# A change to a kernel

A Trainium2 kernel in Tile for eight cores. Each change is traced through the code before it is run; then its result is given, and at the end why.

## The reference

~~~python
import math, functools
import jax, jax.numpy as jnp
from jax import lax
import numpy as np
D_MODEL = 4096
BATCH = 1
SEQ = 256
DEPTH = 1
CHUNK = 64
LEFT_CHUNKS = 8
BAND = LEFT_CHUNKS + 1
ATT_WIDTH = D_MODEL // 2
CONV_WIDTH = D_MODEL - ATT_WIDTH
N_HEADS = 16
HEAD_DIM = ATT_WIDTH // N_HEADS
MAX_REL = 256
CONV_K = 31
PLE_DIM = 256
EPS = 1e-6
NEG_INF = -1e30
IN_COLS = 4 * ATT_WIDTH + 3 * CONV_WIDTH
kernel_name = "hymba_chunked_attn_conformer_conv_block"
def rms_norm(x, g):
    xf = x.astype(jnp.float32)
    y = xf * lax.rsqrt(jnp.mean(xf * xf, axis=-1, keepdims=True) + EPS)
    return (y * g.astype(jnp.float32)).astype(x.dtype)
def layer_norm(x, g, b):
    xf = x.astype(jnp.float32)
    mu = jnp.mean(xf, axis=-1, keepdims=True)
    xc = xf - mu
    var = jnp.mean(xc * xc, axis=-1, keepdims=True)
    y = xc * lax.rsqrt(var + EPS) * g.astype(jnp.float32) + b.astype(jnp.float32)
    return y.astype(x.dtype)
def rel_bias(table):
    i = np.arange(CHUNK)[:, None, None]
    j = np.arange(BAND)[None, :, None]
    k = np.arange(CHUNK)[None, None, :]
    dist = (LEFT_CHUNKS - j) * CHUNK + i - k
    idx = np.clip(dist, -MAX_REL, MAX_REL) + MAX_REL
    return table[:, idx].astype(jnp.float32)
def chunked_attention(q, k, v, table):
    B, T, H, Dh = q.shape
    NC = T // CHUNK
    qc = (q * (Dh ** -0.5)).reshape(B, NC, CHUNK, H, Dh)
    pad = ((0, 0), (LEFT_CHUNKS * CHUNK, 0), (0, 0), (0, 0))
    kc = jnp.pad(k, pad).reshape(B, NC + LEFT_CHUNKS, CHUNK, H, Dh)
    vc = jnp.pad(v, pad).reshape(B, NC + LEFT_CHUNKS, CHUNK, H, Dh)
    s = jnp.stack(
        [jnp.einsum('bcqhd,bckhd->bhcqk', qc, kc[:, j:j + NC],
                    preferred_element_type=jnp.float32) for j in range(BAND)],
        axis=4)
    s = s + rel_bias(table)[None, :, None]
    valid = (np.arange(NC)[:, None] - LEFT_CHUNKS + np.arange(BAND)[None, :]) >= 0
    s = jnp.where(valid[None, None, :, None, :, None], s, NEG_INF)
    pr = jax.nn.softmax(s.reshape(B, H, NC, CHUNK, BAND * CHUNK), axis=-1)
    pr = pr.reshape(B, H, NC, CHUNK, BAND, CHUNK).astype(v.dtype)
    o = functools.reduce(
        lambda acc, t: acc + t,
        [jnp.einsum('bhcqk,bckhd->bcqhd', pr[:, :, :, :, j], vc[:, j:j + NC]) for j in range(BAND)])
    return o.reshape(B, T, H * Dh)
def conv_module(a, g, w_dw, b_dw, ln_g, ln_b, w_pw, b_pw):
    u = a * jax.nn.sigmoid(g)
    u = jnp.pad(u, ((0, 0), (CONV_K - 1, 0), (0, 0)))
    u = lax.conv_general_dilated(
        u, w_dw[:, None, :], window_strides=(1,), padding='VALID',
        dimension_numbers=('NWC', 'WIO', 'NWC'),
        feature_group_count=CONV_WIDTH) + b_dw
    u = jax.nn.silu(layer_norm(u, ln_g, ln_b))
    return u @ w_pw + b_pw
def setup_float32(seed: int = 0) -> dict:
    key = jax.random.key(0)
    ks = jax.random.split(key, 20)
    n = jax.random.normal
    f = jnp.float32
    return {
        "x": n(ks[0], (BATCH, SEQ, D_MODEL), f),
        "p": n(ks[1], (DEPTH, BATCH, SEQ, PLE_DIM), f),
        "norm_in_g": 1.0 + 0.05 * n(ks[2], (DEPTH, D_MODEL), f),
        "w_in": n(ks[3], (DEPTH, D_MODEL, IN_COLS), f) * D_MODEL ** -0.5,
        "rel_table": 0.1 * n(ks[4], (DEPTH, N_HEADS, 2 * MAX_REL + 1), f),
        "w_dw": n(ks[5], (DEPTH, CONV_K, CONV_WIDTH), f) * CONV_K ** -0.5,
        "b_dw": 0.02 * n(ks[6], (DEPTH, CONV_WIDTH), f),
        "conv_ln_g": 1.0 + 0.05 * n(ks[7], (DEPTH, CONV_WIDTH), f),
        "conv_ln_b": 0.02 * n(ks[8], (DEPTH, CONV_WIDTH), f),
        "w_pw": n(ks[9], (DEPTH, CONV_WIDTH, CONV_WIDTH), f) * CONV_WIDTH ** -0.5,
        "b_pw": 0.02 * n(ks[10], (DEPTH, CONV_WIDTH), f),
        "attn_out_g": 1.0 + 0.05 * n(ks[11], (DEPTH, ATT_WIDTH), f),
        "conv_out_g": 1.0 + 0.05 * n(ks[12], (DEPTH, CONV_WIDTH), f),
        "w_out": n(ks[13], (DEPTH, D_MODEL, D_MODEL), f) * D_MODEL ** -0.5,
        "ple_norm_g": 1.0 + 0.05 * n(ks[14], (DEPTH, D_MODEL), f),
        "w_ple_gate": n(ks[15], (DEPTH, D_MODEL, D_MODEL), f) * D_MODEL ** -0.5,
        "b_ple_gate": 0.02 * n(ks[16], (DEPTH, D_MODEL), f),
        "w_ple": n(ks[17], (DEPTH, PLE_DIM, D_MODEL), f) * PLE_DIM ** -0.5,
        "final_g": 1.0 + 0.05 * n(ks[18], (D_MODEL,), f),
    }
def reference_float32(x, p, norm_in_g, w_in, rel_table, w_dw, b_dw, conv_ln_g, conv_ln_b,
              w_pw, b_pw, attn_out_g, conv_out_g, w_out, ple_norm_g, w_ple_gate,
              b_ple_gate, w_ple, final_g):
    B, T, _ = x.shape
    h = x
    for i in range(DEPTH):
        xn = rms_norm(h, norm_in_g[i])
        proj = xn @ w_in[i]
        q, k, v, z_a, a_c, g_c, z_c = jnp.split(
            proj, np.cumsum([ATT_WIDTH] * 4 + [CONV_WIDTH] * 2)[:6].tolist(), axis=-1)
        shp = (B, T, N_HEADS, HEAD_DIM)
        y_a = chunked_attention(q.reshape(shp), k.reshape(shp), v.reshape(shp), rel_table[i])
        y_a = rms_norm(y_a, attn_out_g[i]) * jax.nn.silu(z_a)
        y_c = conv_module(a_c, g_c, w_dw[i], b_dw[i], conv_ln_g[i], conv_ln_b[i], w_pw[i], b_pw[i])
        y_c = rms_norm(y_c, conv_out_g[i]) * jax.nn.silu(z_c)
        h = h + jnp.concatenate([y_a, y_c], axis=-1) @ w_out[i]
        gate = jax.nn.sigmoid(rms_norm(h, ple_norm_g[i]) @ w_ple_gate[i] + b_ple_gate[i])
        h = h + gate * (p[i] @ w_ple[i])
    return rms_norm(h, final_g)
_drawn_inputs = setup_float32
def setup_float32(seed=0):
    import zlib
    import numpy as np
    out = dict(_drawn_inputs(seed))
    spreads = {}
    factors = {'b_dw': 3.814,
     'conv_ln_g': 2.827,
     'conv_ln_b': 8.0,
     'b_pw': 5.087,
     'attn_out_g': 3.434,
     'conv_out_g': 3.451,
     'ple_norm_g': 27.21,
     'b_ple_gate': 64.0}
    for name, (base, spread) in spreads.items():
        noise = np.random.default_rng([zlib.crc32(name.encode()), seed]).standard_normal(out[name].shape)
        drawn = base * np.exp(spread * noise) if base else spread * noise
        out[name] = __import__('jax').numpy.asarray(drawn.astype(out[name].dtype))
    for name, factor in factors.items():
        out[name] = (out[name] * factor).astype(out[name].dtype)
    return out
def setup_inputs():
    return {k: jnp.asarray(v).astype(jnp.bfloat16) for k, v in setup_float32(0).items()}
def reference(**inputs):
    out = reference_float32(**{k: v.astype(jnp.float32) for k, v in inputs.items()})
    return jax.tree.map(lambda v: v.astype(jnp.bfloat16), out)
~~~

## The kernel

This version passes the check below.

~~~python
import concourse.bass as bass
import concourse.tile as tile
from concourse import mybir
from concourse.kernels.custom_comms.operand import DstId, remote_transfer
from concourse.libnrt import PhysicalAddress, get_dma_mask_from_physical, logical_to_physical_core_id
from concourse.masks import make_identity
BF = mybir.dt.bfloat16
F32 = mybir.dt.float32
AF = mybir.ActivationFunctionType
ALU = mybir.AluOpType
AX = mybir.AxisListType
ENG = mybir.EngineType
CORES = ("core_a", "core_b", "hbm")
EPS = 1e-6
NEG = -1e30
def input_shard_spec():
    return {
        "rel_table": (None, CORES, None),
        "w_dw": (None, None, CORES),
        "b_dw": (None, CORES),
        "conv_ln_g": (None, CORES),
        "conv_ln_b": (None, CORES),
        "w_pw": (None, None, CORES),
        "b_pw": (None, CORES),
        "attn_out_g": (None, CORES),
        "conv_out_g": (None, CORES),
        "w_out": (None, None, CORES),
        "ple_norm_g": (None, CORES),
        "w_ple_gate": (None, None, CORES),
        "b_ple_gate": (None, CORES),
        "w_ple": (None, None, CORES),
        "final_g": (CORES,),
    }
def kernel(tc: tile.TileContext, ins: dict, outs: list) -> None:
    nc = tc.nc
    out = outs[0]
    with (
        tc.sbuf_pool(name="const", bufs=1) as cp,
        tc.sbuf_pool(name="wgt", bufs=1) as wp,
        tc.sbuf_pool(name="work", bufs=1) as sb,
        tc.psum_pool(name="ps", bufs=1) as pp,
    ):
        _body(tc, nc, ins, out, cp, wp, sb, pp)
def _body(tc, nc, ins, out, cp, wp, sb, pp):
    x = ins["x"][0]
    w_in = ins["w_in"][0]
    pid = nc.sync.partition_id()
    half = pid % 2
    own0 = half * 1536 + 1024
    oth0 = half * (-1536) + 2560
    def ct(shape, dt, name):
        return cp.tile(shape, dt, name=name, tag=name)
    def wt(shape, dt, name, tag=None, bufs=1):
        return sb.tile(shape, dt, name=name, tag=tag or name, bufs=bufs)
    def acc(name):
        return pp.tile([128, 512], F32, name=name, tag="acc", bufs=5)
    def trp(shape, dt, name):
        return pp.tile(shape, dt, name=name, tag="tr", bufs=3)
    def wchunk(shape, name):
        return wp.tile(shape, BF, name=name, tag="w", bufs=19)
    st_all = ct([128, 8, 4], F32, "st_all")
    s_full = ct([128, 8, 514], BF, "s_all")
    s_all = s_full[:, :, 0:512]
    ya_full = ct([128, 8, 520], BF, "ya_all")
    ya_all = ya_full[:, :, 0:516]
    yc_full = ct([128, 8, 520], BF, "yc_all")
    yc_all = yc_full[:, :, 0:516]
    xo = [ct([128, 1024 + 4 * (c == 2)], BF, f"xo{c}") for c in range(3)]
    xr = [ct([128, 1024 + 4 * (c == 2)], BF, f"xr{c}") for c in range(3)]
    h1_all = ct([128, 8, 514], BF, "h1_all")
    h_all = [s_full, h1_all]
    o_all = [ya_full[:], yc_full[:]]
    with (
        tc.manual_schedule(engines={ENG.PE, ENG.SP, ENG.DVE, ENG.Activation, ENG.Pool}),
        tc.collective(
            replica_groups=[list(range(8))],
            shared_outs=[t[:] for t in (*xr, st_all, s_full, ya_full, yc_full, h1_all)],
            sems=12,
        ) as cc,
    ):
        def exchange(i, dst, src):
            inc = cc.remote_dma_broadcast_einops(
                dst[:].bitcast(mybir.dt.uint16) if dst.dtype == BF else dst[:], src[:].bitcast(mybir.dt.uint16) if src.dtype == BF else src[:], remote_sem=cc.sems[i], repeat="R p f -> S p R f"
            )
            cc.wait_inc(cc.sems[i], inc, acquire=[dst[:]])
        vec0 = ct([20, 128], BF, "vec0")
        warm = ct([128, 512], BF, "warm")
        nc.vector.memset(warm[:], 0.0)
        wps = acc("warm_ps")
        def warm_up(n):
            for _ in range(n):
                nc.tensor.matmul(wps[:], lhsT=warm[:, 0:128], rhs=warm[:], start=True, stop=True)
        warm_up(5)
        ident = ct([128, 128], BF, "ident")
        make_identity(nc, ident[:])
        xs, wa = [], []
        def load_x(ci):
            xc = wt([128, 2, 512], BF, f"xs{ci}", "xs", 4)
            for lo, hi in ((0, 256), (256, 512)) if ci == 0 else ((0, 512),):
                cols = slice(ci * 512 + lo, ci * 512 + hi) if ci < 2 else bass.ds(own0 + (ci - 2) * 512, 512)
                (nc.scalar if ci == 0 else nc.sync).dma_start(
                    out=xc[:, :, lo:hi], in_=x[:, cols].rearrange("(t p) k -> p t k", p=128))
                if ci == 0 and lo == 0:
                    nc.scalar.dma_start(out=vec0[0:8, :], in_=ins["norm_in_g"][0, 0:1024].rearrange("(a b) -> a b", b=128))
            xs.append(xc)
        def rows_of(ci):
            return ci * 512 if ci < 2 else own0 + (ci - 2) * 512 if ci < 5 else oth0 + (ci - 5) * 512
        def w_rows(ci, n, col):
            r = rows_of(ci)
            return w_in[slice(r, r + n) if ci < 2 else bass.ds(r, n), bass.ds(pid * 256 + col, 256)].rearrange("(c p) n -> p c n", p=128)
        def gate_dma(dma, behind):
            if behind is not None:
                tc.add_manual_dep(dma.ins, behind.ins.name, mybir.DependencyInfo(mybir.DependencyClass.Sync, mybir.DependencyReason.DATA),
                                  reason="the exchange goes first")
        def load_wa(ci, behind=None):
            wc = wchunk([128, 4, 512], f"wa{ci}")
            for g in range(2):
                gate_dma(nc.sync.dma_start(out=wc[:, :, g * 256:(g + 1) * 256], in_=w_rows(ci, 512, 8192 + 2048 * g)), None if g else behind)
            wa.append(wc)
        for ci in range(5):
            load_x(ci)
            load_wa(ci)
            if ci == 1:
                nc.sync.dma_start(out=vec0[8:20, :], in_=ins["norm_in_g"][0, bass.ds(own0, 1536)].rearrange("(a b) -> a b", b=128))
        omsg = [ct([128, 520], BF, f"omsg{t}") for t in range(2)]
        for m in omsg:
            nc.gpsimd.memset(m[:, 516:518].bitcast(F32), 0.0)
            nc.gpsimd.memset(m[:, 518:520].bitcast(F32), 4096 * EPS / 8)
        antid = ct([128, 128], BF, "antid")
        nc.gpsimd.memset(antid[:], 0.0)
        nc.gpsimd.affine_select(out=antid[:], in_=antid[:], compare_op=ALU.not_equal, fill=1.0,
                                base=-127, pattern=[[1, 128]], channel_multiplier=1)
        for t in (ya_full, yc_full):
            nc.gpsimd.memset(t[:, :, 516:520], 0.0)
        onesb = ct([128, 1], BF, "onesb")
        nc.vector.memset(onesb[:], 1.0)
        mhalf = ct([128, 2], F32, "mhalf")
        nc.vector.memset(mhalf[:], -0.5)
        vec1 = ct([78, 128], BF, "vec1")
        nc.gpsimd.dma_start(out=vec1[0:62, :], in_=ins["w_dw"][0].rearrange("k (j p) -> (k j) p", p=128))
        row = 62
        vrow = {}
        for nm in ("b_dw", "conv_ln_g", "conv_ln_b", "b_pw", "attn_out_g", "conv_out_g", "ple_norm_g"):
            n = ins[nm].shape[1] // 128
            nc.gpsimd.dma_start(out=vec1[row:row + n, :], in_=ins[nm][0].rearrange("(a b) -> a b", b=128))
            vrow[nm] = row
            row += n
        hank = [ct([128, 256], BF, f"hank{h}") for h in range(2)]
        for h in range(2):
            base = ins["rel_table"][0, h:h + 1, 129:385]
            ap = bass.AP(base.tensor, base.offset, [[1, 128], [1, 256]])
            nc.gpsimd.dma_start(out=hank[h][:], in_=ap)
        p_sb = ct([128, 2, 256], BF, "p_sb")
        nc.gpsimd.dma_start(out=p_sb[:], in_=ins["p"][0, 0].rearrange("(t p) k -> p t k", p=128))
        b_bc = ct([128, 512], BF, "b_bc")
        nc.gpsimd.dma_start(out=b_bc[:], in_=ins["b_ple_gate"][0:1, :].broadcast_to([128, 512]))
        gf_bc = ct([128, 512], BF, "gf_bc")
        nc.gpsimd.dma_start(out=gf_bc[:], in_=ins["final_g"][:].unsqueeze(0).broadcast_to([128, 512]))
        def load_in(name, base, behind=None, cs=range(4), tiles=None):
            tiles = [] if tiles is None else tiles
            for c in cs:
                t = wchunk([128, 8, 256], f"{name}{c}")
                for lo, ci in ((0, 4), (4, 5)) if c == 2 else ((0, 2 * c),):
                    n = 4 if c == 2 else 8
                    gate_dma(nc.sync.dma_start(out=t[:, lo:lo + n, :], in_=w_rows(ci, n * 128, base)), behind if c == cs[0] and lo == 0 else None)
                tiles.append(t)
            return lambda kt: tiles[kt // 8][:, kt % 8, :]
        def load_512(name, w, cs, behind=None):
            for c in cs:
                t = wchunk([128, 4, 512], f"{name}{c}")
                gate_dma(nc.sync.dma_start(out=t[:], in_=w[c * 512:(c + 1) * 512, :].rearrange("(c p) n -> p c n", p=128)), behind if c == cs[0] else None)
                big[name].append(t)
        big = {"wo": [], "wg": []}
        wo = lambda kt: big["wo"][kt // 4][:, kt % 4, :]
        wg = lambda kt: big["wg"][kt // 4][:, kt % 4, :]
        xT = [ct([128, 256], BF, f"xT{k}") for k in range(8)]
        for part in (xo, xr):
            xT += [part[k // 4][:, k % 4 * 256:(k % 4 + 1) * 256] for k in range(12)]
        ssq = ct([128, 2, 2], F32, "ssq")
        ssq_own = ct([128, 2, 3], F32, "ssq_own")
        gin = ct([128, 20], F32, "gin")
        def load_gin(lo, n):
            gin_ps = trp([128, 20], BF, f"gin_ps{lo}")
            nc.tensor.transpose(gin_ps[:, 0:lo + n], vec0[0:lo + n, :], ident[0:lo + n, 0:lo + n])
            nc.vector.tensor_copy(gin[:, lo:lo + n], gin_ps[:, lo:lo + n])
        def chip_of(arm):
            me = arm.logical % 8
            return me, [logical_to_physical_core_id(arm.logical - me + r, arm.node_id_4 & 1, trn_type="TRN2") for r in range(8)]
        def send_pair(c):
            u16 = mybir.dt.uint16
            for arm in tc.SwitchCoreId([ENG.Pool], n=256):
                me, chip = chip_of(arm)
                to = PhysicalAddress.from_phys(chip[me ^ 1])
                mask = get_dma_mask_from_physical(chip[me], chip[me ^ 1])
                assert mask == 0xffff
                cc.remote_dma_fused([remote_transfer(
                    dst_ids=[DstId(rid=to.rid, pnc=to.pnc)], dma_engine_mask=mask,
                    remote_sem=cc.sems[9 + c].sem, src=xo[c][:].bitcast(u16), dst=xr[c][:].bitcast(u16))])
            cc.wait_inc(cc.sems[9 + c], 16, acquire=[xr[c][:]])
        def xpose(kt):
            ci, q = kt // 4, kt % 4
            tp = trp([128, 256], BF, f"xtp{kt}")
            for t in range(2):
                nc.tensor.transpose(tp[:, t * 128:(t + 1) * 128], xs[ci][:, t, q * 128:(q + 1) * 128], ident[:])
            if kt in (0, 8):
                load_gin(kt, 12 if kt else 8)
            last = nc.vector.tensor_scalar(out=xT[kt][:] if kt < 8 else xT[kt], in0=tp[:], scalar1=gin[:, kt:kt + 1], scalar2=None, op0=ALU.mult)
            if q == 0:
                dst, at = (ssq, ci) if ci < 2 else (ssq_own, ci - 2)
                for t in range(2):
                    jk = wt([128, 512], BF, f"sqj{kt}_{t}", "sqj", 2)
                    nc.scalar.activation(jk[:], xs[ci][:, t, :], AF.Square, accum_out=dst[:, t, at:at + 1])
            if ci >= 2 and q == 3:
                if ci == 4:
                    last = nc.vector.tensor_reduce(out=xo[2][:, 1024:1028].bitcast(F32), in_=ssq_own[:], axis=AX.X, op=ALU.add)
                send_pair(ci - 2)
                load_wa(ci + 3, last)
        def rsqrt_cols(name, ssum, n, width=2):
            ms = wt([128, width], F32, name + "_ms")
            nc.vector.tensor_scalar(out=ms[:], in0=ssum, scalar1=1.0 / n, scalar2=EPS, op0=ALU.mult, op1=ALU.add)
            r = wt([128, width], F32, name)
            nc.gpsimd.tensor_tensor(out=r[:], in0=ms[:], in1=mhalf[:, 0:width], op=ALU.pow)
            return r
        def bcast_prep(name, r, w):
            r2 = wt([128, 2, w], BF, name + "_2")
            nc.vector.tensor_copy(r2[:, 0, :], r[:])
            nc.vector.tensor_tensor(out=r2[:, 1, :], in0=r[:], in1=r2[:, 0, :], op=ALU.subtract)
            wide = wt([128, 2 * w, 128], BF, name + "_w")
            nc.vector.tensor_copy(wide[:], r2[:].rearrange("p a b -> p (a b)").unsqueeze(2).broadcast_to([128, 2 * w, 128]))
            return wide
        def bcast_rows(ps, wide, w):
            for i in range(w):
                for part in range(2):
                    nc.tensor.matmul(ps[:, i * 128:(i + 1) * 128], lhsT=wide[:, part * w + i, :], rhs=ident[:],
                                     start=(part == 0), stop=(part == 1))
        w = {}
        XT = lambda k: xT[k][:] if k < 8 else xT[k]
        def break_loads():
            w["q"] = load_in("wq", 0)
            w["k"] = load_in("wk", 2048)
            w["v"] = load_in("wv", 4096)
            w["za"] = load_in("wza", 6144)
            w["zc"] = []
            load_in("wzc", 12288, None, range(2), w["zc"])
        ag = [acc(f"ag{i}") for i in range(4)]
        for kt in range(34):
            if kt < 20:
                xpose(kt)
            if kt == 20:
                break_loads()
            if kt < 2:
                warm_up(1)
            if kt == 31:
                sx = wt([128, 2], F32, "sx")
                nc.vector.tensor_reduce(out=sx[:], in_=ssq[:], axis=AX.X, op=ALU.add)
                for part in (xo, xr):
                    nc.vector.tensor_tensor(out=sx[:], in0=sx[:], in1=part[2][:, 1024:1028].bitcast(F32), op=ALU.add)
                rx = rsqrt_cols("rx", sx[:], 4096)
                rows_x = bcast_prep("rbx", rx, 2)
            k = kt - 2
            if k >= 0:
                for i in range(4):
                    nc.tensor.matmul(ag[i][:, 0:256], lhsT=wa[k // 4][:, k % 4, i * 128:(i + 1) * 128], rhs=XT(k),
                                     start=(k == 0), stop=(k == 31))
        wq, wk, wv, wza, wzc_t = w["q"], w["k"], w["v"], w["za"], w["zc"]
        for h in range(2):
            nc.gpsimd.memset(hank[h][0:64, 0:64], NEG)
        vec_ps = trp([128, 78], BF, "vec_ps")
        nc.tensor.transpose(vec_ps[:], vec1[:], ident[0:78, 0:78])
        vec = ct([128, 78], F32, "vec")
        nc.vector.tensor_copy(vec[:], vec_ps[:])
        hv = ct([128, 4], F32, "hv")
        r0 = vrow["conv_ln_g"]
        nc.vector.tensor_scalar(out=hv[:], in0=vec[:, r0:r0 + 4], scalar1=0.5, scalar2=None, op0=ALU.mult)
        def vcol(nm, j):
            return vec[:, vrow[nm] + j:vrow[nm] + j + 1]
        def proj_T(name, w, j, ps=None, kts=range(32)):
            ps = ps or acc(name)
            for kt in kts:
                nc.tensor.matmul(ps[:, 0:256], lhsT=w(kt)[:, j * 128:(j + 1) * 128], rhs=XT(kt), start=(kt == 0), stop=(kt == 31))
            return ps
        qT, kT, v = [], [], []
        q0 = proj_T("q0", wq, 0, kts=range(6))
        rb_ps = trp([128, 256], F32, "rb_ps")
        bcast_rows(rb_ps, rows_x, 2)
        rb = ct([128, 256], F32, "rb")
        nc.vector.tensor_copy(rb[:], rb_ps[:])
        upad = ct([128, 2, 286], F32, "upad")
        nc.gpsimd.memset(upad[:, :, 0:30], 0.0)
        for j in (1, 0):
            gh = wt([128, 256], F32, f"gh{j}", "f1", 5)
            nc.vector.scalar_tensor_tensor(out=gh[:], in0=ag[2 + j][:, 0:256], scalar=0.5, in1=rb[:], op0=ALU.mult, op1=ALU.mult)
            th = wt([128, 256], F32, f"gth{j}", "th", 2)
            nc.scalar.activation(th[:], gh[:], AF.Tanh)
            ah = wt([128, 256], F32, f"ah{j}", "f1", 5)
            nc.vector.scalar_tensor_tensor(out=ah[:], in0=ag[j][:, 0:256], scalar=0.5, in1=rb[:], op0=ALU.mult, op1=ALU.mult)
            nc.vector.scalar_tensor_tensor(out=upad[:, j, 30:286], in0=th[:], scalar=1.0, in1=ah[:], op0=ALU.add, op1=ALU.mult)
        cacc = ct([128, 2, 256], F32, "cacc")
        cpool = ct([128, 256], F32, "cpool")
        ub = ct([128, 2, 256], BF, "ub")
        usq = ct([128, 2, 256], BF, "usq")
        cextra = ct([128, 256], F32, "cextra")
        cpool2 = ct([128, 256], F32, "cpool2")
        chains = [(0, cacc[:, 0, :], list(range(16))), (1, cacc[:, 1, :], list(range(11))), (0, cextra[:], list(range(16, 31)))]
        taps = []
        for i in range(16):
            for j, dst, ks in chains:
                if i < len(ks):
                    taps.append((j, dst, ks[i], i == 0))
        def run_taps(n):
            for j, dst, k, first in [taps.pop(0) for _ in range(min(n, len(taps)))]:
                src = upad[:, j, k:k + 256]
                w = vec[:, 2 * k + j:2 * k + j + 1]
                if k == 0:
                    nc.vector.tensor_scalar(out=dst, in0=src, scalar1=w, scalar2=vcol("b_dw", j), op0=ALU.mult, op1=ALU.add)
                elif first:
                    nc.vector.tensor_scalar(out=dst, in0=src, scalar1=w, scalar2=None, op0=ALU.mult)
                else:
                    nc.vector.scalar_tensor_tensor(out=dst, in0=src, scalar=w, in1=dst, op0=ALU.mult, op1=ALU.add)
        for k in range(11, 31):
            dst = cpool2 if k % 2 else cpool
            pr = dst if k < 13 else wt([128, 256], F32, f"pr{k}", "pr", 3)
            nc.scalar.activation(pr[:], upad[:, 1, k:k + 256], AF.Copy, scale=vec[:, 2 * k + 1:2 * k + 2])
            if k >= 13:
                nc.gpsimd.tensor_tensor(out=dst[:], in0=dst[:], in1=pr[:], op=ALU.add)
        nc.gpsimd.tensor_tensor(out=cpool[:], in0=cpool[:], in1=cpool2[:], op=ALU.add)
        run_taps(5)
        for j in range(2):
            ps = proj_T(f"q{j}", wq, j, *((q0, range(6, 32)) if j == 0 else ()))
            t = ct([128, 256], BF, f"qT{j}")
            nc.vector.scalar_tensor_tensor(out=t[:], in0=ps[:, 0:256], scalar=128 ** -0.5, in1=rb[:], op0=ALU.mult, op1=ALU.mult)
            qT.append(t)
            run_taps(11)
        for j in range(2):
            ps = proj_T(f"k{j}", wk, j)
            t = ct([128, 256], BF, f"kT{j}")
            nc.vector.tensor_tensor(out=t[:], in0=ps[:, 0:256], in1=rb[:], op=ALU.mult)
            kT.append(t)
            run_taps(11)
        run_taps(100)
        nc.gpsimd.tensor_tensor(out=cacc[:, 1, :], in0=cacc[:, 1, :], in1=cpool[:], op=ALU.add)
        nc.scalar.copy(ub[:, 1, :], cacc[:, 1, :])
        nc.scalar.activation(usq[:, 1, :], cacc[:, 1, :], AF.Square)
        nc.vector.tensor_tensor(out=cacc[:, 0, :], in0=cacc[:, 0, :], in1=cextra[:], op=ALU.add)
        nc.vector.tensor_copy(ub[:, 0, :], cacc[:, 0, :])
        nc.scalar.activation(usq[:, 0, :], cacc[:, 0, :], AF.Square)
        def v_mm(t, ps, kts):
            for kt in kts:
                nc.tensor.matmul(ps[:, 0:256], lhsT=XT(kt)[:, t * 128:(t + 1) * 128], rhs=wv(kt), start=(kt == 0), stop=(kt == 31))
        def v_out(t, ps):
            vt = ct([128, 256], BF, f"v{t}")
            nc.scalar.activation(vt[:], ps[:, 0:256], AF.Copy, scale=rx[:, t:t + 1])
            v.append(vt)
        vps = [acc("v0"), acc("v1")]
        v_mm(0, vps[0], range(32))
        v_mm(1, vps[1], range(12))
        st_ps = trp([128, 4], F32, "st_ps")
        for t in range(2):
            for i, src in enumerate((ub, usq)):
                for j in range(2):
                    nc.tensor.matmul(st_ps[:, 2 * i + t:2 * i + t + 1], lhsT=src[:, j, t * 128:(t + 1) * 128], rhs=onesb[:],
                                     start=(j == 0), stop=(j == 1))
        st = ct([128, 4], F32, "st")
        stcopy = nc.vector.tensor_copy(st[:], st_ps[:])
        exchange(0, st_all, st)
        wzc = load_in("wzc", 12288, stcopy, range(2, 4), wzc_t)
        wpw_t = []
        for c in range(2):
            t = wchunk([128, 8, 256], f"wpw{c}")
            nc.sync.dma_start(out=t[:], in_=ins["w_pw"][0, c * 1024:(c + 1) * 1024, :].rearrange("(c p) n -> p c n", p=128))
            wpw_t.append(t)
        wpw = lambda kt: wpw_t[kt // 8][:, kt % 8, :]
        load_512("wo", ins["w_out"][0], range(4))
        v_mm(1, vps[1], range(12, 32))
        v_out(0, vps[0])
        v_out(1, vps[1])
        pT_ps = trp([128, 512], BF, "pT_ps")
        for c in range(2):
            for t in range(2):
                nc.tensor.transpose(pT_ps[:, c * 256 + t * 128:c * 256 + (t + 1) * 128], p_sb[:, t, c * 128:(c + 1) * 128], ident[:])
        pT = ct([128, 512], BF, "pT")
        nc.scalar.copy(pT[:], pT_ps[:])
        tot = wt([128, 4], F32, "lntot")
        nc.vector.tensor_reduce(out=tot[:], in_=st_all[:].rearrange("p r c -> p c r"), axis=AX.X, op=ALU.add)
        mean = wt([128, 2], F32, "lnmean")
        nc.vector.tensor_scalar(out=mean[:], in0=tot[:, 0:2], scalar1=1.0 / 2048, scalar2=None, op0=ALU.mult)
        nmsq = wt([128, 2], F32, "lnnmsq")
        nc.vector.scalar_tensor_tensor(out=nmsq[:], in0=mean[:], scalar=-2048.0, in1=mean[:], op0=ALU.mult, op1=ALU.mult)
        vs = wt([128, 2], F32, "lnvs")
        nc.vector.tensor_tensor(out=vs[:], in0=tot[:, 2:4], in1=nmsq[:], op=ALU.add)
        nc.vector.tensor_scalar(out=vs[:], in0=vs[:], scalar1=0.0, scalar2=None, op0=ALU.max)
        ms = wt([128, 2], F32, "rl_ms")
        nc.vector.tensor_scalar(out=ms[:], in0=vs[:], scalar1=1.0 / 2048, scalar2=EPS, op0=ALU.mult, op1=ALU.add)
        rl = wt([128, 4], F32, "rl")
        nc.gpsimd.tensor_tensor(out=rl[:, 0:2], in0=ms[:], in1=mhalf[:, 0:2], op=ALU.pow)
        nc.vector.scalar_tensor_tensor(out=rl[:, 2:4], in0=mean[:], scalar=-1.0, in1=rl[:, 0:2], op0=ALU.mult, op1=ALU.mult)
        rows_l = bcast_prep("rbl", rl, 4)
        P, sps, nms = {}, {}, {}
        for h in range(2):
            for t in range(2):
                n = 128 * (t + 1)
                sp = acc(f"s{h}{t}")
                nc.tensor.matmul(sp[:, 0:n], lhsT=qT[h][:, t * 128:(t + 1) * 128], rhs=kT[h][:, 0:n], start=True, stop=False)
                if t == 1:
                    nc.tensor.matmul(sp[:, 0:128], lhsT=hank[h][:, 128:256], rhs=antid[:], start=False, stop=False)
                nc.tensor.matmul(sp[:, n - 128:n], lhsT=hank[h][:, 0:128], rhs=antid[:], start=False, stop=True)
                nm = wt([128, 1], F32, f"nm{h}{t}", "nm", 4)
                nc.vector.tensor_reduce(out=nm[:], in_=sp[:, 0:n], axis=AX.X, op=ALU.max, negate=True)
                sps[h, t], nms[h, t] = sp, nm
        def softmax(h):
            for t in range(2):
                n = 128 * (t + 1)
                pe = wt([128, 256], BF, f"pe{h}{t}", "pe", 4)
                sm = wt([128, 1], F32, f"sm{h}{t}", "sm", 4)
                nc.scalar.activation(pe[:, 0:n], sps[h, t][:, 0:n], AF.Exp, bias=nms[h, t][:], accum_out=sm[:])
                rs = wt([128, 1], F32, f"rs{h}{t}", "rs", 4)
                nc.vector.reciprocal(rs[:], sm[:])
                pn = wt([128, 256], BF, f"pn{h}{t}", "pn", 4)
                nc.vector.tensor_scalar(out=pn[:, 0:n], in0=pe[:, 0:n], scalar1=rs[:], scalar2=None, op0=ALU.mult)
                P[h, t] = pn
        def gated_z(name, w, j, g):
            ps = proj_T(f"{name}{j}", w, j)
            zh = wt([128, 256], F32, f"{name}zh{j}", "f1", 5)
            nc.vector.scalar_tensor_tensor(out=zh[:], in0=ps[:, 0:256], scalar=0.5, in1=rb[:], op0=ALU.mult, op1=ALU.mult)
            th = wt([128, 256], F32, f"{name}th{j}", "th", 2)
            nc.scalar.activation(th[:], zh[:], AF.Tanh)
            zg = wt([128, 256], F32, f"{name}zg{j}", "f1", 5)
            nc.vector.tensor_scalar(out=zg[:], in0=zh[:], scalar1=vcol(g, j), scalar2=None, op0=ALU.mult)
            z = ct([128, 256], F32, f"{name}z{j}")
            nc.vector.scalar_tensor_tensor(out=z[:], in0=th[:], scalar=1.0, in1=zg[:], op0=ALU.add, op1=ALU.mult)
            return z
        def out_message(name, pairs, dst_all, slot, z, bias):
            msg = ct([128, 516], BF, f"msg_{name}")
            sq = wt([128, 512], BF, f"sq_{name}")
            for j, ps in enumerate(pairs):
                cs = slice(j * 256, (j + 1) * 256)
                if bias is None:
                    nc.scalar.activation(sq[:, cs], ps[:, 0:256], AF.Square)
                    nc.vector.tensor_tensor(out=msg[:, cs], in0=ps[:, 0:256], in1=z[j][:], op=ALU.mult)
                else:
                    nc.scalar.activation(sq[:, cs], ps[:, 0:256], AF.Square, bias=vcol(bias, j))
                    nc.vector.scalar_tensor_tensor(out=msg[:, cs], in0=ps[:, 0:256], scalar=vcol(bias, j), in1=z[j][:], op0=ALU.add, op1=ALU.mult)
            return msg, sq
        def send_message(name, msg, sq, dst_all, slot):
            sp = trp([128, 2], F32, f"sps_{name}")
            for t in range(2):
                for j in range(2):
                    nc.tensor.matmul(sp[:, t:t + 1], lhsT=sq[:, j * 256 + t * 128:j * 256 + (t + 1) * 128], rhs=onesb[:],
                                     start=(j == 0), stop=(j == 1))
            done = nc.vector.tensor_copy(msg[:, 512:516].bitcast(F32), sp[:])
            exchange(slot, dst_all, msg)
            return done
        softmax(0)
        softmax(1)
        za = [gated_z("za", wza, 0, "attn_out_g")]
        ln_ps = trp([128, 512], F32, "ln_ps")
        bcast_rows(ln_ps, rows_l, 4)
        PT = {}
        for h in range(2):
            tp = trp([128, 384], BF, f"ptp{h}")
            nc.tensor.transpose(tp[:, 0:128], P[h, 0][:, 0:128], ident[:])
            nc.tensor.transpose(tp[:, 128:256], P[h, 1][:, 0:128], ident[:])
            nc.tensor.transpose(tp[:, 256:384], P[h, 1][:, 128:256], ident[:])
            t_ = wt([128, 384], BF, f"pt{h}", "pt", 2)
            nc.scalar.copy(t_[:], tp[:])
            PT[h] = t_
        s_loc = ct([128, 512], BF, "s_loc")
        for j in range(2):
            un = wt([128, 256], F32, f"un{j}", "f1", 5)
            nc.vector.tensor_tensor(out=un[:], in0=cacc[:, j, :], in1=ln_ps[:, 0:256], op=ALU.mult)
            un2 = wt([128, 256], F32, f"uns{j}", "f1", 5)
            nc.vector.tensor_tensor(out=un2[:], in0=un[:], in1=ln_ps[:, 256:512], op=ALU.add)
            vh = wt([128, 256], F32, f"vh{j}", "f1", 5)
            nc.vector.tensor_scalar(out=vh[:], in0=un2[:], scalar1=hv[:, j:j + 1], scalar2=hv[:, 2 + j:3 + j], op0=ALU.mult, op1=ALU.add)
            th = wt([128, 256], F32, f"lth{j}", "th", 2)
            nc.scalar.activation(th[:], vh[:], AF.Tanh)
            sdone = nc.vector.scalar_tensor_tensor(out=s_loc[:, j * 256:(j + 1) * 256], in0=th[:], scalar=1.0, in1=vh[:], op0=ALU.add, op1=ALU.mult)
        exchange(1, s_all, s_loc)
        load_512("wo", ins["w_out"][0], range(4, 6), behind=sdone)
        za.append(gated_z("za", wza, 1, "attn_out_g"))
        O = []
        for h in range(2):
            ps = acc(f"o{h}")
            vh_ = [v[k][:, h * 128:(h + 1) * 128] for k in range(2)]
            nc.tensor.matmul(ps[:, 0:128], lhsT=vh_[0], rhs=PT[h][:, 0:128], start=True, stop=True)
            nc.tensor.matmul(ps[:, 128:256], lhsT=vh_[0], rhs=PT[h][:, 128:256], start=True, stop=False)
            nc.tensor.matmul(ps[:, 128:256], lhsT=vh_[1], rhs=PT[h][:, 256:384], start=False, stop=True)
            O.append(ps)
        amsg, asq = out_message("a", O, ya_all, 2, za, None)
        zc = [gated_z("zc", wzc, 0, "conv_out_g")]
        adone = send_message("a", amsg, asq, ya_all, 2)
        load_512("wo", ins["w_out"][0], range(6, 7), behind=adone)
        xloc = ct([128, 2, 512], BF, "xloc")
        nc.sync.dma_start(out=xloc[:], in_=x[:, bass.ds(pid * 512, 512)].rearrange("(t p) k -> p t k", p=128))
        load_512("wo", ins["w_out"][0], range(7, 8))
        wple = ct([128, 2, 512], BF, "wple")
        nc.sync.dma_start(out=wple[:], in_=ins["w_ple"][0].rearrange("(c p) n -> p c n", p=128))
        zc.append(gated_z("zc", wzc, 1, "conv_out_g"))
        C = []
        for j in range(2):
            ps = acc(f"pw{j}")
            for kt in range(16):
                nc.tensor.matmul(ps[:, 0:256], lhsT=wpw(kt)[:, j * 128:(j + 1) * 128], rhs=s_all[:, kt // 2, (kt % 2) * 256:(kt % 2 + 1) * 256],
                                 start=(kt == 0), stop=(kt == 15))
            C.append(ps)
        cmsg, csq = out_message("c", C, yc_all, 3, zc, "b_pw")
        def out_proj(name, src, t, k0, ps=None, kts=range(16)):
            ps = ps or acc(name)
            for kt in kts:
                o = (kt % 2) * 256 + t * 128
                nc.tensor.matmul(ps[:], lhsT=src[:, kt // 2, o:o + 128], rhs=wo(k0 + kt), start=(kt == 0), stop=(kt == 15))
            return ps
        def msg_rstd(name, src):
            s = wt([128, 2], F32, name + "_s")
            nc.vector.tensor_reduce(out=s[:], in_=src[:, :, 512:516].bitcast(F32).rearrange("p r c -> p c r"), axis=AX.X, op=ALU.add)
            return rsqrt_cols(name, s[:], 2048)
        ra = msg_rstd("ra", ya_all)
        PA0 = out_proj("pa0", ya_all, 0, 0, kts=range(4))
        cdone = send_message("c", cmsg, csq, yc_all, 3)
        load_512("wg", ins["w_ple_gate"][0], range(6), behind=cdone)
        out_proj("pa0", ya_all, 0, 0, PA0, range(4, 16))
        PA1 = out_proj("pa1", ya_all, 1, 0, kts=range(6))
        rc = msg_rstd("rc", yc_all)
        hb, hmsg = [], []
        def h_first(t, PA):
            t1 = wt([128, 512], F32, f"h1_{t}", "big", 4)
            nc.vector.scalar_tensor_tensor(out=t1[:], in0=PA[:], scalar=ra[:, t:t + 1], in1=xloc[:, t, :], op0=ALU.mult, op1=ALU.add)
            return t1
        def h_second(t, PC, t1):
            b = ct([128, 512], BF, f"hb{t}")
            nc.vector.scalar_tensor_tensor(out=b[:], in0=PC[:], scalar=rc[:, t:t + 1], in1=t1[:], op0=ALU.mult, op1=ALU.add)
            hb.append(b)
            m = ct([128, 514], BF, f"hmsg{t}")
            jk = wt([128, 512], BF, f"hj{t}", "sqj", 2)
            nc.scalar.activation(jk[:], b[:], AF.Square, accum_out=m[:, 512:514].bitcast(F32))
            hmsg.append(m)
        def h_send(t):
            tp = trp([128, 512], BF, f"htp{t}")
            for j in range(4):
                cs = slice(j * 128, (j + 1) * 128)
                nc.tensor.transpose(tp[:, cs], hb[t][:, cs], ident[:])
            for j in range(4):
                cs = slice(j * 128, (j + 1) * 128)
                last = nc.vector.tensor_scalar(out=hmsg[t][:, cs], in0=tp[:, cs], scalar1=vcol("ple_norm_g", j), scalar2=None, op0=ALU.mult)
            exchange(4 + t, h_all[t], hmsg[t])
            return last
        t10 = h_first(0, PA0)
        PC0 = out_proj("pc0", yc_all, 0, 16)
        h_second(0, PC0, t10)
        out_proj("pa1", ya_all, 1, 0, PA1, range(6, 10))
        hdone = h_send(0)
        load_512("wg", ins["w_ple_gate"][0], range(6, 8), behind=hdone)
        out_proj("pa1", ya_all, 1, 0, PA1, range(10, 16))
        t11 = h_first(1, PA1)
        PC1 = out_proj("pc1", yc_all, 1, 16)
        h_second(1, PC1, t11)
        ple = []
        for t in range(2):
            ps = acc(f"ple{t}")
            for c in range(2):
                nc.tensor.matmul(ps[:], lhsT=pT[:, c * 256 + t * 128:c * 256 + (t + 1) * 128], rhs=wple[:, c, :], start=(c == 0), stop=(c == 1))
            e = ct([128, 512], F32, f"ple{t}")
            nc.scalar.activation(e[:], ps[:], AF.Copy, scale=0.5)
            ple.append(e)
        def gate_mm(t, cs, ps, kts):
            for kt in kts:
                j = kt % 4
                nc.tensor.matmul(ps[:, 0:cs.stop - cs.start], lhsT=h_all[t][:, kt // 4, j * 128:(j + 1) * 128], rhs=wg(kt)[:, cs],
                                 start=(kt == 0), stop=(kt == 31))
        def rh_of(t):
            s = wt([128, 1], F32, f"rh{t}_s")
            nc.vector.tensor_reduce(out=s[:], in_=h_all[t][:, :, 512:514].bitcast(F32).rearrange("p r c -> p c r"), axis=AX.X, op=ALU.add)
            return rsqrt_cols(f"rh{t}", s[:], 4096, 1)
        cols = [[slice(0, 256), slice(256, 512)], [slice(0, 256), slice(256, 384), slice(384, 512)]]
        def gate(t, c, ps, rh):
            cs = cols[t][c]
            w = cs.stop - cs.start
            n = f"{t}{c}"
            gp = wt([128, 256], F32, f"gp{n}", "f1", 5)
            nc.vector.scalar_tensor_tensor(out=gp[:, 0:w], in0=ps[:, 0:w], scalar=rh[:], in1=b_bc[:, cs], op0=ALU.mult, op1=ALU.add)
            th = wt([128, 256], F32, f"gt{n}", "th", 2)
            nc.scalar.activation(th[:, 0:w], gp[:, 0:w], AF.Tanh, scale=0.5)
            t2 = wt([128, 256], F32, f"t2{n}", "f1", 5)
            nc.vector.scalar_tensor_tensor(out=t2[:, 0:w], in0=th[:, 0:w], scalar=1.0, in1=ple[t][:, cs], op0=ALU.add, op1=ALU.mult)
            h2 = wt([128, 256], F32, f"h2{n}", "f1", 5)
            nc.vector.tensor_tensor(out=h2[:, 0:w], in0=t2[:, 0:w], in1=hb[t][:, cs], op=ALU.add)
            m = omsg[t]
            jk = wt([128, 512], BF, f"oj{n}", "sqj", 2)
            nc.scalar.activation(jk[:, 0:w], h2[:, 0:w], AF.Square, accum_out=m[:, 512 + 2 * c:514 + 2 * c].bitcast(F32))
            return nc.vector.scalar_tensor_tensor(out=m[:, cs], in0=h2[:, 0:w], scalar=64.0, in1=gf_bc[:, cs], op0=ALU.mult, op1=ALU.mult)
        def send_out(t, lo, hi, slot):
            dst, src = o_all[t].bitcast(mybir.dt.uint16), omsg[t][:].bitcast(mybir.dt.uint16)
            for arm in tc.SwitchCoreId([ENG.Pool], n=256):
                me, chip = chip_of(arm)
                to = PhysicalAddress.from_phys(chip[0])
                cc.remote_dma_fused([remote_transfer(
                    dst_ids=[DstId(rid=to.rid, pnc=to.pnc)], dma_engine_mask=get_dma_mask_from_physical(chip[me], chip[0]),
                    remote_sem=cc.sems[slot].sem, src=src[:, lo:hi], dst=dst[:, me, lo:hi])])
                if me == 0:
                    arrivals = sum(bin(get_dma_mask_from_physical(c, chip[0])).count("1") for c in chip)
                    cc.wait_inc(cc.sems[slot], arrivals, acquire=[o_all[t][:, :, lo:hi]])
        def final_rstd(t):
            s = wt([128, 1], F32, f"rf{t}_s")
            nc.vector.tensor_reduce(out=s[:], in_=o_all[t][:, :, 512:520].bitcast(F32), axis=AX.XY, op=ALU.add)
            r = wt([128, 1], F32, f"rf{t}")
            nc.gpsimd.tensor_tensor(out=r[:], in0=s[:], in1=mhalf[:, 0:1], op=ALU.pow)
            return r
        def final_store(t, rf, eng, r0, nr, behind=None):
            ob = wchunk([128, 4, 512], f"ob{t}_{r0}")
            dst, src = ob[:, 0:nr, :], o_all[t][:, r0:r0 + nr, 0:512]
            if eng == "a":
                nc.scalar.activation(dst, src, AF.Copy, scale=rf[:])
            else:
                (nc.vector if eng == "v" else nc.gpsimd).tensor_scalar(out=dst, in0=src, scalar1=rf[:], scalar2=None, op0=ALU.mult)
            gate_dma(nc.sync.dma_start(out=out[0, t * 128:(t + 1) * 128, r0 * 512:(r0 + nr) * 512], in_=dst), behind)
        G0 = [acc("g00"), acc("g01")]
        gate_mm(0, cols[0][0], G0[0], range(20))
        h_send(1)
        rh0 = rh_of(0)
        gate_mm(0, cols[0][0], G0[0], range(20, 32))
        gate(0, 0, G0[0], rh0)
        rh1 = rh_of(1)
        gate_mm(0, cols[0][1], G0[1], range(32))
        gate(0, 1, G0[1], rh0)
        send_out(0, 0, 520, 6)
        G1 = [acc(f"g1{c}") for c in range(3)]
        gate_mm(1, cols[1][0], G1[0], range(32))
        gate(1, 0, G1[0], rh1)
        send_out(1, 0, 256, 7)
        rf0 = final_rstd(0)
        gate_mm(1, cols[1][1], G1[1], range(32))
        gate(1, 1, G1[1], rh1)
        final_store(0, rf0, "v", 0, 2)
        gate_mm(1, cols[1][2], G1[2], range(32))
        odone = gate(1, 2, G1[2], rh1)
        send_out(1, 256, 520, 8)
        final_store(0, rf0, "v", 2, 2, odone)
        final_store(0, rf0, "v", 4, 2)
        final_store(0, rf0, "a", 6, 2)
        rf1 = final_rstd(1)
        final_store(1, rf1, "v", 0, 1)
        final_store(1, rf1, "v", 1, 2)
        final_store(1, rf1, "a", 3, 2)
        final_store(1, rf1, "v", 5, 2)
        final_store(1, rf1, "v", 7, 1)
~~~

## The check

Each version is built for the chip and then run in the instruction-level simulator with its race detector on. The run must end, and the outputs must be finite and agree with the reference within bounds. A version can fail by a data race, a semaphore race, a deadlock, NaN or inf, wrong values, a read of memory that it has not written, or a refusal by the build. The simulator fills memory that was never written with NaN and refuses most reads of bytes that still belong to an earlier tile. Tile gives a tile its slot at its first write; tiles of one tag take their slots in the order in which the code first writes them, while other ready work may be reordered; a deadlock over slots is found when the kernel is built.

## Change 1, to the kernel above

~~~diff
--- before.py
+++ after.py
@@ -65,8 +65,8 @@
     ya_all = ya_full[:, :, 0:516]
     yc_full = ct([128, 8, 520], BF, "yc_all")
     yc_all = yc_full[:, :, 0:516]
-    xo = [ct([128, 1024 + 4 * (c == 2)], BF, f"xo{c}") for c in range(3)]
-    xr = [ct([128, 1024 + 4 * (c == 2)], BF, f"xr{c}") for c in range(3)]
+    xo = ct([128, 12 * 256 + 4], BF, "xo")
+    xr = ct([128, 12 * 256 + 4], BF, "xr")
     h1_all = ct([128, 8, 514], BF, "h1_all")
     h_all = [s_full, h1_all]
     o_all = [ya_full[:], yc_full[:]]
@@ -74,8 +74,8 @@
         tc.manual_schedule(engines={ENG.PE, ENG.SP, ENG.DVE, ENG.Activation, ENG.Pool}),
         tc.collective(
             replica_groups=[list(range(8))],
-            shared_outs=[t[:] for t in (*xr, st_all, s_full, ya_full, yc_full, h1_all)],
-            sems=12,
+            shared_outs=[t[:] for t in (xr, st_all, s_full, ya_full, yc_full, h1_all)],
+            sems=10,
         ) as cc,
     ):
         def exchange(i, dst, src):
@@ -119,9 +119,12 @@
             wa.append(wc)
         for ci in range(5):
             load_x(ci)
-            load_wa(ci)
+            if ci < 2:
+                load_wa(ci)
             if ci == 1:
                 nc.sync.dma_start(out=vec0[8:20, :], in_=ins["norm_in_g"][0, bass.ds(own0, 1536)].rearrange("(a b) -> a b", b=128))
+        for ci in range(2, 5):
+            load_wa(ci)
         omsg = [ct([128, 520], BF, f"omsg{t}") for t in range(2)]
         for m in omsg:
             nc.gpsimd.memset(m[:, 516:518].bitcast(F32), 0.0)
@@ -145,17 +148,6 @@
             nc.gpsimd.dma_start(out=vec1[row:row + n, :], in_=ins[nm][0].rearrange("(a b) -> a b", b=128))
             vrow[nm] = row
             row += n
-        hank = [ct([128, 256], BF, f"hank{h}") for h in range(2)]
-        for h in range(2):
-            base = ins["rel_table"][0, h:h + 1, 129:385]
-            ap = bass.AP(base.tensor, base.offset, [[1, 128], [1, 256]])
-            nc.gpsimd.dma_start(out=hank[h][:], in_=ap)
-        p_sb = ct([128, 2, 256], BF, "p_sb")
-        nc.gpsimd.dma_start(out=p_sb[:], in_=ins["p"][0, 0].rearrange("(t p) k -> p t k", p=128))
-        b_bc = ct([128, 512], BF, "b_bc")
-        nc.gpsimd.dma_start(out=b_bc[:], in_=ins["b_ple_gate"][0:1, :].broadcast_to([128, 512]))
-        gf_bc = ct([128, 512], BF, "gf_bc")
-        nc.gpsimd.dma_start(out=gf_bc[:], in_=ins["final_g"][:].unsqueeze(0).broadcast_to([128, 512]))
         def load_in(name, base, behind=None, cs=range(4), tiles=None):
             tiles = [] if tiles is None else tiles
             for c in cs:
@@ -175,7 +167,7 @@
         wg = lambda kt: big["wg"][kt // 4][:, kt % 4, :]
         xT = [ct([128, 256], BF, f"xT{k}") for k in range(8)]
         for part in (xo, xr):
-            xT += [part[k // 4][:, k % 4 * 256:(k % 4 + 1) * 256] for k in range(12)]
+            xT += [part[:, k * 256:(k + 1) * 256] for k in range(12)]
         ssq = ct([128, 2, 2], F32, "ssq")
         ssq_own = ct([128, 2, 3], F32, "ssq_own")
         gin = ct([128, 20], F32, "gin")
@@ -186,7 +178,7 @@
         def chip_of(arm):
             me = arm.logical % 8
             return me, [logical_to_physical_core_id(arm.logical - me + r, arm.node_id_4 & 1, trn_type="TRN2") for r in range(8)]
-        def send_pair(c):
+        def send_pair():
             u16 = mybir.dt.uint16
             for arm in tc.SwitchCoreId([ENG.Pool], n=256):
                 me, chip = chip_of(arm)
@@ -195,8 +187,8 @@
                 assert mask == 0xffff
                 cc.remote_dma_fused([remote_transfer(
                     dst_ids=[DstId(rid=to.rid, pnc=to.pnc)], dma_engine_mask=mask,
-                    remote_sem=cc.sems[9 + c].sem, src=xo[c][:].bitcast(u16), dst=xr[c][:].bitcast(u16))])
-            cc.wait_inc(cc.sems[9 + c], 16, acquire=[xr[c][:]])
+                    remote_sem=cc.sems[9].sem, src=xo[:].bitcast(u16), dst=xr[:].bitcast(u16))])
+            cc.wait_inc(cc.sems[9], 16, acquire=[xr[:]])
         def xpose(kt):
             ci, q = kt // 4, kt % 4
             tp = trp([128, 256], BF, f"xtp{kt}")
@@ -204,17 +196,12 @@
                 nc.tensor.transpose(tp[:, t * 128:(t + 1) * 128], xs[ci][:, t, q * 128:(q + 1) * 128], ident[:])
             if kt in (0, 8):
                 load_gin(kt, 12 if kt else 8)
-            last = nc.vector.tensor_scalar(out=xT[kt][:] if kt < 8 else xT[kt], in0=tp[:], scalar1=gin[:, kt:kt + 1], scalar2=None, op0=ALU.mult)
+            nc.vector.tensor_scalar(out=xT[kt][:] if kt < 8 else xT[kt], in0=tp[:], scalar1=gin[:, kt:kt + 1], scalar2=None, op0=ALU.mult)
             if q == 0:
                 dst, at = (ssq, ci) if ci < 2 else (ssq_own, ci - 2)
                 for t in range(2):
                     jk = wt([128, 512], BF, f"sqj{kt}_{t}", "sqj", 2)
                     nc.scalar.activation(jk[:], xs[ci][:, t, :], AF.Square, accum_out=dst[:, t, at:at + 1])
-            if ci >= 2 and q == 3:
-                if ci == 4:
-                    last = nc.vector.tensor_reduce(out=xo[2][:, 1024:1028].bitcast(F32), in_=ssq_own[:], axis=AX.X, op=ALU.add)
-                send_pair(ci - 2)
-                load_wa(ci + 3, last)
         def rsqrt_cols(name, ssum, n, width=2):
             ms = wt([128, width], F32, name + "_ms")
             nc.vector.tensor_scalar(out=ms[:], in0=ssum, scalar1=1.0 / n, scalar2=EPS, op0=ALU.mult, op1=ALU.add)
@@ -243,28 +230,53 @@
             w["zc"] = []
             load_in("wzc", 12288, None, range(2), w["zc"])
         ag = [acc(f"ag{i}") for i in range(4)]
-        for kt in range(34):
-            if kt < 20:
-                xpose(kt)
-            if kt == 20:
-                break_loads()
-            if kt < 2:
-                warm_up(1)
-            if kt == 31:
+        def ag_mm(k):
+            for i in range(4):
+                nc.tensor.matmul(ag[i][:, 0:256], lhsT=wa[k // 4][:, k % 4, i * 128:(i + 1) * 128], rhs=XT(k),
+                                 start=(k == 0), stop=(k == 31))
+        for kt in range(2):
+            xpose(kt)
+            warm_up(1)
+        for kt in range(6):
+            if kt < 6:
+                xpose(kt + 2)
+            ag_mm(kt)
+        for kt in range(8, 11):
+            xpose(kt)
+        ag_mm(6)
+        for kt in range(11, 14):
+            xpose(kt)
+        ag_mm(7)
+        for kt in range(14, 20):
+            xpose(kt)
+        last = nc.vector.tensor_reduce(out=xo[:, 3072:3076].bitcast(F32), in_=ssq_own[:], axis=AX.X, op=ALU.add)
+        send_pair()
+        hank = [ct([128, 256], BF, f"hank{h}") for h in range(2)]
+        for h in range(2):
+            base = ins["rel_table"][0, h:h + 1, 129:385]
+            ap = bass.AP(base.tensor, base.offset, [[1, 128], [1, 256]])
+            nc.gpsimd.dma_start(out=hank[h][:], in_=ap)
+        p_sb = ct([128, 2, 256], BF, "p_sb")
+        nc.gpsimd.dma_start(out=p_sb[:], in_=ins["p"][0, 0].rearrange("(t p) k -> p t k", p=128))
+        b_bc = ct([128, 512], BF, "b_bc")
+        nc.gpsimd.dma_start(out=b_bc[:], in_=ins["b_ple_gate"][0:1, :].broadcast_to([128, 512]))
+        gf_bc = ct([128, 512], BF, "gf_bc")
+        nc.gpsimd.dma_start(out=gf_bc[:], in_=ins["final_g"][:].unsqueeze(0).broadcast_to([128, 512]))
+        for h in range(2):
+            nc.gpsimd.memset(hank[h][0:64, 0:64], NEG)
+        for ci in range(5, 8):
+            load_wa(ci, last if ci == 5 else None)
+        break_loads()
+        for kt in range(8, 32):
+            if kt == 24:
                 sx = wt([128, 2], F32, "sx")
                 nc.vector.tensor_reduce(out=sx[:], in_=ssq[:], axis=AX.X, op=ALU.add)
                 for part in (xo, xr):
-                    nc.vector.tensor_tensor(out=sx[:], in0=sx[:], in1=part[2][:, 1024:1028].bitcast(F32), op=ALU.add)
+                    nc.vector.tensor_tensor(out=sx[:], in0=sx[:], in1=part[:, 3072:3076].bitcast(F32), op=ALU.add)
                 rx = rsqrt_cols("rx", sx[:], 4096)
                 rows_x = bcast_prep("rbx", rx, 2)
-            k = kt - 2
-            if k >= 0:
-                for i in range(4):
-                    nc.tensor.matmul(ag[i][:, 0:256], lhsT=wa[k // 4][:, k % 4, i * 128:(i + 1) * 128], rhs=XT(k),
-                                     start=(k == 0), stop=(k == 31))
+            ag_mm(kt)
         wq, wk, wv, wza, wzc_t = w["q"], w["k"], w["v"], w["za"], w["zc"]
-        for h in range(2):
-            nc.gpsimd.memset(hank[h][0:64, 0:64], NEG)
         vec_ps = trp([128, 78], BF, "vec_ps")
         nc.tensor.transpose(vec_ps[:], vec1[:], ident[0:78, 0:78])
         vec = ct([128, 78], F32, "vec")
~~~

### Trace

1. The diff, hunk by hunk.
 - `xo`, `xr`: three tiles each (1024, 1024, 1028 columns) become one tile each of 3076 BF columns.
 - `shared_outs` takes one `xr`; `sems` goes from 12 to 10.
 - Load loop: `load_x(0)`, `load_wa(0)`, `load_x(1)`, `load_wa(1)`, `vec0`, `load_x(2..4)`, then `load_wa(2..4)`. Tags "xs" (4 slots) and "w" (19 slots).
 - `hank`, `p_sb`, `b_bc`, `gf_bc` loads move on the Pool queue behind the send.
 - `xT` slices index the single tile.
 - `send_pair()` sends once on `cc.sems[9]`.
 - `xpose` loses the per-chunk send and `load_wa(ci + 3, last)`.
 - The main loop is split into pieces, with `ag_mm`; the `hank` memset moves up.

2. Shapes. `12 * 256 + 4` = 3076 columns, 6152 bytes; before, 2048 + 2048 + 2056 = 6152. Space is unchanged apart from any padding. `part[:, k * 256:(k + 1) * 256]` for k = 11 ends at 3072, and the partial sums take 3072:3076, four BF = two F32. `ssq_own` is [128,2,3] reduced over X to [128,2]; the output is [128,2] F32. Byte offset 6144 is divisible by 4. The shapes match.

3. Semaphores. Indices used: `exchange` 0, 1, 2, 3, 4, 5; `send_out` 6, 7, 8; `send_pair` 9. That is ten, 0 to 9, so `sems=10` covers them. `cc.wait_inc(cc.sems[9], 16, ...)` expects 16: the mask is asserted to be 0xffff, sixteen engines, the same count per transfer as the earlier per-chunk sends used. One transfer goes to each core from its partner `me ^ 1`. No second increment meets this wait.

4. xs slots. "xs" has 4 slots and five tiles xs0..xs4. `load_x(4)` on the SP queue waits for the slot of xs0, released by the readers of xs0: transposes kt 0..3 and the Square activations at kt 0. Could SP then block something that those readers need? Under `tc.manual_schedule` with SP included, SP runs in code order. xs0 is loaded by `nc.scalar`, and so is `vec0[0:8]`. Transposes of kt 0..3 need xs0, `ident`, and `tr` slots; the evacuation needs `gin` 0..8 from `vec0[0:8]`. None needs SP work queued after `load_x(4)`. They do not wait for `ag_mm` either: `ag_mm(0)` comes after xpose(2) on PE and needs wa0, which is queued before `load_x(4)`. `ag_mm(1)` follows xpose(3). So xs0 is released.

5. Now wa2..wa4, queued after `load_x(4)`. Their first reader is `ag_mm(8)`, after `send_pair`. wa0 serves k 0..3 and wa1 k 4..7, both early. In the pre-send code, `ag_mm(0..7)` only. PE order: xpose 0,1; then (xpose 2, mm 0) to (xpose 7, mm 5); xpose 8,9,10; mm 6; xpose 11,12,13; mm 7; xpose 14..19. All kt 0..19 once; mm 0..7 once; later `range(8, 32)` gives 8..31. `start` at k = 0, `stop` at k = 31. Complete.

6. Does each `ag_mm(k)` read an `xT` written earlier in code? `ag_mm(5)` follows xpose(7); `ag_mm(6)` and 7 read xT6, xT7. k = 8..19 read `xo`, written by xpose 8..19. k = 20..31 read `xr`, whose arrival is declared by `wait_inc(..., acquire=[xr[:]])`. Weight rows: ci 2..4 use `own0 + (ci-2)*512`, ci 5..7 use `oth0 + (ci-5)*512`. For half 0, own0 = 1024 and oth0 = 2560; the partner (half 1) owns 1536 + 1024 = 2560. The arriving `xr` column k matches row block oth0 + k*128. Correct.

7. `gin`: kt = 8 calls `load_gin(8, 12)`, which needs `vec0[8:20]`, queued on SP after `load_wa(1)`, before `load_x(2)`. `load_gin(8,12)` transposes `vec0[0:20]`, output columns 0:20, copies 8:20. Unchanged.

8. "tr" slots (3). Each xpose takes one and its DVE multiply releases it. At kt 0 the order of first writes is xtp0, gin_ps0, xtp1; the copy and multiply release in DVE order. At kt 8 likewise. No DVE entry in this stretch waits on a later PE entry. "acc" (5): `warm_ps` plus ag0..3 fill five. `q0` then takes the slot of `warm_ps`, last used by `warm_up(1)` at kt 1. `st_ps` and later code unchanged.

9. Is the whole of `xo` written before the send? xpose 8..19 write columns 0:3072; `last` writes 3072:3076. `send_pair()` follows all of them. `ssq_own` is filled at kt = 8, 12, 16 (q == 0, at = 0, 1, 2), each t. So `ssq_own` is wholly written, and `ssq` at kt 0 and 4.

10. Does the incoming write to `xr` race with a local access? `xr` has no earlier local write or read; bufs is 1 and the tag is its own. The readers come after the wait. A partner's early write finds no prior user.

11. "sx": at kt == 24 the DVE reads `xr[:, 3072:3076]`, after the wait declared for `xr[:]`. `rx` uses Pool pow, then `rows_x`; the `mhalf` memset precedes. `bcast_prep` yields "rbx", used by `bcast_rows` later. One concern is whether `xr[:, 20*...]` indices for `ag_mm(20)` need anything else: no, columns 0:256 of `xr`.

12. Pool queue. Before: the `omsg`, `antid`, `ya_full`, `yc_full` memsets, `vec1` DMAs, then hank etc. Now the send sits ahead of hank, p_sb, b_bc, gf_bc. Is the send's Pool wait resolvable? It waits on DVE `last`, hence on Square activations and PE transposes, none of which needs hank or p_sb. Then `wait_inc` on sems[9]: which engine holds that wait is left out; if Pool blocks there, it awaits only the partner's send, and the partner issues its send before its own wait. No cycle.

13. hank memset against its DMA: `nc.gpsimd.memset(hank[h][0:64, 0:64], NEG)` overwrites part of the landed tile, WAW. Both are traced Tile accesses; the DMA is first in code and the memset waits on its completion. The language says Tile tracks RAW/WAR/WAW. Pool then waits longer at this point, yet the next Pool work, `rx` pow, feeds DVE only. The load of `rel_table` has no dependency on Pool's later work. `p_sb` and the rest are issued before the memset. No cycle. The first readers of hank are the score matmuls, far later.

14. "w" slots (19). Order of first writes: wa0, wa1, wa2..4, wa5..7 (8), then wq 4, wk 4, wv 4 (20), wza. The 20th, wv3, waits for wa0's release after `ag_mm(3)`; wza0..3 wait for wa1..wa4, and wzc0, wzc1 for wa5, wa6 (whose readers end at k = 23 and 27). Can those readers depend on SP work behind the wait? wa5..7 are queued ahead of `break_loads`, and nothing in `ag_mm` needs SP later. The release of wa5 needs `xr`, from the partner's Pool. The partner's Pool send needs its own transposes, ahead. Fine. The order of 'w' first writes is wa then `break_loads`, same as before.

15. `load_wa(ci, last if ci == 5 else None)` gates wa5's g = 0 DMA on `last`, a DVE instruction. `last` does not wait on SP work behind wa5, because x4 and vec0 are ahead of it. Sync edge, acyclic. In code, `last` is traced earlier than the DMA, so the edge runs forward.

16. Names. `last` is module-local in `_body`; `h_send` has its own local `last`. `ag_mm`, `w`, `XT` exist; `w` as a dict is defined before `break_loads`. `run_taps` makes its own local `w`. `if kt < 6` is always true. `hank`, `p_sb`, `b_bc`, `gf_bc` are used only after their new place. `xpose` now references `xT[kt]`: a tile slice for kt ≥ 8. `xo[:].bitcast(u16)` has 3076 elements on both sides. `warm_up(1)` twice in the first loop, total seven, matching before.

17. Remote transfer size: 128 rows of 6152 bytes each; the printed lines do not show a size cap in `remote_dma_fused`. The Trainium skill's limit is on descriptors per engine (65,535 on the HWDGE queues) and the Pool ring space; 128 rows at one or two descriptors each stay small. Rows of 6152 bytes exceed the preferred 4096-byte packet, which is a preference, not a refusal, and `exchange(1, ...)`-style transfers give no larger example. Semaphore ordering with several descriptors per engine: the skill says the increment is strongly ordered after that engine's writes.

18. Weighing. No step leaves an unordered access or a cycle. The riskiest new access is the single write into the whole `xr`, closed by `cc.wait_inc(cc.sems[9], 16, acquire=[xr[:]])`; the next is the "xs"/"w" order on SP, closed in steps 4 and 14. The remaining doubt is the larger remote transfer and the unseen builder. The forecast is that the version passes.

Verdict before the run: it passes the check (chance of passing: 86 in 100).

### Result

The version passed the check.

## Why change 1 passed

A near version gave wrong values:

~~~text
AssertionError: relative error 2.930830e-01 > 2e-2
assert 0.29308300328820464 < 0.02
~~~

From that version to this one:

~~~diff
--- before.py
+++ after.py
@@ -263,4 +263,6 @@
         gf_bc = ct([128, 512], BF, "gf_bc")
         nc.gpsimd.dma_start(out=gf_bc[:], in_=ins["final_g"][:].unsqueeze(0).broadcast_to([128, 512]))
+        for h in range(2):
+            nc.gpsimd.memset(hank[h][0:64, 0:64], NEG)
         for ci in range(5, 8):
             load_wa(ci, last if ci == 5 else None)
~~~

The change could most easily have broken at the chunk mask. The removed block held the `hank` loads, and the two-line loop `nc.gpsimd.memset(hank[h][0:64, 0:64], NEG)` stood after the main loop. The passing version sets both down again, loads first, fill after, all before the score matmuls.

The code decides the case. `antid` is one where row plus column is 127, so the diagonal-block matmul on `hank[h][:, 0:128]` adds `hank[127-k, q]` to score (q, k). The fill covers q < 64 with k from 64 to 127: queries of the block's first chunk against keys of its second. The reference has no such future chunk in its band.

The near version differs only by lacking that loop. Each such score then keeps a finite bias from `rel_table` instead of -1e30, so rows 0 to 63 and 128 to 191 attend one chunk ahead. No memory is unwritten, since the DMA fills all of `hank`. That fits the finite "relative error 2.930830e-01 > 2e-2"; the message names no tensor, but the two lines are the whole difference.

The fill must land after the load and before the matmuls. Tile tracks these accesses in code order, so it orders both pairs.

The trace in hindsight. The forecast was right. Step 13 decided it: load, then fill, then the score matmuls as first readers. It did not say that the fill is the chunk mask. Its clause that the `rx` pow "feeds DVE only" is false: `v_out` also reads `rx`, as the `scale` of a `nc.scalar.activation`. That reader comes later in code and nothing ahead of the fill waits for it, so the finding of no cycle stands.

Step 4 is false in "They do not wait for `ag_mm` either": with xpose(kt + 2) before ag_mm(kt), `xpose(3)` follows `ag_mm(0)` on PE. The finding stands, because wa0 is queued ahead of `load_x(4)`.

Step 12 left open which engine holds `cc.wait_inc`. By default it executes nothing; later accesses of `xr` wait for the count.

Step 17 guessed at the transfer's descriptors and at the unseen builder. The pass settles that build and simulator accept the 6152-byte rows; a chip run is not run.

To carry over. When a change moves a load that a later partial fill corrects, check that the fill moved with it, still after the load and before the first reader. If it is lost, the result is finite and no memory check speaks.
